# A change to a kernel

A Trainium2 kernel in Tile. Each change is traced through the code before it is run; then its result is given, and at the end why.

## The inputs

From the reference program:

~~~python
D_MODEL = 1024
BATCH = 1
SEQ = 512
DEPTH = 2
CTX_LEN = 256
GRID_W = 64
HEAD_DIM = 64
MIX_DIM = D_MODEL
NORM_EPS = 1e-6
RWKV_HEADS = D_MODEL // 4 // HEAD_DIM
RWKV_DIM = RWKV_HEADS * HEAD_DIM
RWKV_W_LORA = 64
RWKV_A_LORA = 64
RWKV_G_LORA = 128
RWKV_COLS = 3 * RWKV_DIM + 2 * RWKV_W_LORA + 2 * RWKV_A_LORA + RWKV_G_LORA
RWKV_GN_EPS = 64e-5
MLA_HEADS = D_MODEL // 2 // HEAD_DIM
MLA_NOPE = 64
MLA_ROPE = 32
MLA_V = HEAD_DIM
MLA_QK = MLA_NOPE + MLA_ROPE
MLA_Q_RANK = D_MODEL // 2
MLA_KV_RANK = D_MODEL // 4
MLA_DIM = MLA_HEADS * MLA_V
MLA_COLS = MLA_Q_RANK + MLA_KV_RANK + MLA_ROPE
Q_BLOCK = 128
ROPE_BASE = 10000.0
MLSTM_HEADS = D_MODEL // 4 // HEAD_DIM
MLSTM_QK = HEAD_DIM // 2
MLSTM_V = HEAD_DIM
MLSTM_DIM = MLSTM_HEADS * MLSTM_V
MLSTM_CHUNK = 64
GATE_SOFTCAP = 15.0
MLSTM_COLS = 2 * MLSTM_HEADS * MLSTM_QK + 2 * MLSTM_DIM + 4 * MLSTM_HEADS
IN_COLS = RWKV_COLS + MLA_COLS + MLSTM_COLS
FFN_HIDDEN = -(-8 * D_MODEL // (3 * 256)) * 256
~~~

The reference program's inputs, by name, type and shape:

~~~text
x: float32 [1, 512, 1024]
c: float32 [1, 1024]
ctx: float32 [1, 256, 1024]
c_ctx: float32 [1024]
mod_w: float32 [2, 1024, 6144]
mod_b: float32 [2, 6144]
norm1_g: float32 [2, 1024]
norm2_g: float32 [2, 1024]
w_in: float32 [2, 1024, 2736]
w_out: float32 [2, 1024, 1024]
ffn_w_in: float32 [2, 1024, 5632]
ffn_w_out: float32 [2, 2816, 1024]
rwkv_mu: float32 [2, 1152]
rwkv_w0: float32 [2, 2, 256]
rwkv_w2: float32 [2, 2, 64, 256]
rwkv_a0: float32 [2, 2, 256]
rwkv_a2: float32 [2, 2, 64, 256]
rwkv_g2: float32 [2, 128, 256]
rwkv_k_k: float32 [2, 256]
rwkv_k_a: float32 [2, 256]
rwkv_r_k: float32 [2, 4, 64]
rwkv_ln_g: float32 [2, 256]
rwkv_ln_b: float32 [2, 256]
mla_q_norm_g: float32 [2, 512]
mla_w_uq: float32 [2, 512, 768]
mla_kv_norm_g: float32 [2, 256]
mla_w_ukv: float32 [2, 256, 1024]
mla_q_qknorm_g: float32 [2, 96]
mla_k_qknorm_g: float32 [2, 96]
mlstm_conv_w: float32 [2, 3, 256]
mlstm_conv_b: float32 [2, 256]
mlstm_i_b: float32 [2, 2, 4]
mlstm_f_b: float32 [2, 2, 4]
mlstm_norm_g: float32 [2, 256]
~~~

## The kernel

This version passes the check below. Parts that the changes do not touch are left out, as marked.

~~~python
import math
from contextlib import ExitStack
import numpy as np
import concourse.bass as bass
import concourse.tile as tile
from concourse import mybir
from concourse._compat import with_exitstack
F32 = mybir.dt.float32
F32R = mybir.dt.float32r
I32 = mybir.dt.int32
AF = mybir.ActivationFunctionType
ALU = mybir.AluOpType
AX = mybir.AxisListType
PSUM = bass.MemoryType.PSUM
DRAM = bass.MemoryType.DRAM
P = 128
D = 1024
KD = D // P
TL, TC = 512, 256
T = TL + TC
NT = T // P
DEPTH = 2
FH = 2816
KF = FH // P
PARTS = (8, 7, 7)
EPS = 1e-6
GN_EPS = 64e-5
CDEC = 0.5 * math.exp(-0.5)
QK_SCALE = 96.0 ** -0.5
MAGIC = float(0x5F3759DF)
N_IN = 22
COLS = {}
# ... lines 33 to 38 left out
N_COL = _n
MOD_PE = [m for k in range(KD) for m in (k, KD + k)]
MOD_DVE = [(0, m) for m in range(16, 48)] + [(1, m) for m in range(48)]
def constants():
# ... lines 43 to 58 left out
    c["c_maskn"] = np.tile(-0.5 * (s > t), (2, 1)).astype(f)
    lev = [(s // l == t // l) & (s % l < l // 2) & (t % l >= l // 2) for l in (32, 64)]
    c["c_lev"] = np.tile(np.stack(lev, 1), (2, 1, 1)).astype(f)
    c["c_id16"] = np.tile(np.eye(16, dtype=f)[None], (P, 1, 1))
# ... lines 63 to 65 left out
    c["c_r64"] = np.tile((np.arange(256) % 64 != 0).astype(f), (P, 1))
# ... lines 67 to 76 left out
def pack(inp):
# ... lines 78 to 80 left out
    def cm(w, width=P):
        *b, K, M = w.shape
        w = w.reshape(*b, K // P, P, M // width, width)
        n = len(b)
        return np.ascontiguousarray(w.transpose(*range(n), n + 2, n + 1, n, n + 3))
    def km(w):
        *b, K, M = w.shape
        n = len(b)
        return np.ascontiguousarray(w.reshape(*b, K // P, P, M).transpose(*range(n), n + 1, n, n + 2))
    o["xT"] = km(np.concatenate([a["x"][0], a["ctx"][0]], 0).T)
    o["cT"] = km(np.stack([a["c"][0], a["c_ctx"]], 1))
    mw = a["mod_w"]
    o["mod_p"] = cm(mw[0])[MOD_PE]
    o["mod_d"] = np.stack([np.ascontiguousarray(mw[l, :, m * P:m * P + P].T) for l, m in MOD_DVE])
    o["cB"] = np.broadcast_to(np.stack([a["c"][0], a["c_ctx"]], 0), (P, 2, D)).copy()
# ... lines 96 to 101 left out
    def heads(v, axis):
        s = v.shape
        v = v.reshape(*s[:axis], 2, 2, 64, *s[axis + 1:])
        return np.swapaxes(v, axis, axis + 1).reshape(s)
    wo = a["w_out"]
    o["w_out"] = cm(np.concatenate([heads(wo[:, :256], 1), wo[:, 256:]], 1))
    fi = cm(a["ffn_w_in"])
    o["ffn_in"] = np.ascontiguousarray(np.stack([fi[:, :KF], fi[:, KF:]], 2))
# ... lines 110 to 113 left out
    o["w2"] = a["rwkv_w2"].reshape(DEPTH, P, 256)
    o["a2"] = a["rwkv_a2"].reshape(DEPTH, P, 256)
    o["g2"] = np.ascontiguousarray(heads(a["rwkv_g2"], 2))
    col = lambda v: v.reshape(DEPTH, -1, P).transpose(0, 2, 1)
    vec = {"g1": a["norm1_g"], "g2": a["norm2_g"], "mu": a["rwkv_mu"], "w0": a["rwkv_w0"], "a0": a["rwkv_a0"],
           "kk": a["rwkv_k_k"], "ka": a["rwkv_k_a"], "rk": a["rwkv_r_k"], "lng": heads(a["rwkv_ln_g"], 1),
           "lnb": heads(a["rwkv_ln_b"], 1), "qn": a["mla_q_norm_g"], "kvn": a["mla_kv_norm_g"], "cw": a["mlstm_conv_w"],
           "cb": a["mlstm_conv_b"], "mn": a["mlstm_norm_g"]}
    o["cols"] = np.ascontiguousarray(np.concatenate([col(vec[n]) for n in COLS], 2).transpose(1, 0, 2))
    o["mod_b"] = np.ascontiguousarray(col(a["mod_b"]).transpose(1, 0, 2))
# ... lines 124 to 133 left out
def trunk(ctx, tc, I, out, dbg=None):
    nc = tc.nc
    pe, ve, ac, gp, sp = nc.tensor, nc.vector, nc.scalar, nc.gpsimd, nc.sync
    cst = ctx.enter_context(tc.tile_pool(name="cst", bufs=1))
    wp = ctx.enter_context(tc.tile_pool(name="wp", bufs=2))
    hp = ctx.enter_context(tc.tile_pool(name="hp", bufs=8))
    sm = ctx.enter_context(tc.tile_pool(name="sm", bufs=2))
    dr = ctx.enter_context(tc.tile_pool(name="dr", bufs=1, space=DRAM))
    def dump(name, ap):
        if dbg is not None and name in dbg:
            gp.dma_start(out=dbg[name], in_=ap)
    def const(name, pool=None):
        t = (pool or cst).tile(list(I[name].shape), F32, name=name, tag=name, bufs=1)
        sp.dma_start(out=t, in_=I[name])
        return t
    cT = const("cT")
# ... lines 150 to 153 left out
    ident, flip = idj[:, 0], idj[:, 1]
    ones1, hsel = sel[:, 0:1], sel[:, 1:3]
    rows = const("rows")
    kbs = const("c_kb")
# ... lines 158 to 164 left out
    one128 = cst.tile([P, P], F32, name="one128")
    gp.memset(one128, 1.0)
    idr = cst.tile([P, P], F32R, name="idr")
    ac.activation(idr, ident, AF.Copy)
    def col(l, name, j=0, n=1):
        a = COLS[name][0] + j
        return cols[:, l, a:a + n]
    def rsqrt(dst, src, w, tag):
        t = sm.tile([P, 24], F32, name="nwt" + tag, bufs=1)[:, :w]
        ve.tensor_scalar(dst.bitcast(I32), src.bitcast(I32), 1, None, ALU.logical_shift_right)
        ve.tensor_scalar(dst.bitcast(I32), dst.bitcast(I32), -1.0, MAGIC, ALU.mult, ALU.add)
        for _ in range(3):
            ve.tensor_tensor(t, dst, dst, ALU.mult)
            ve.scalar_tensor_tensor(t, t, -0.5, src, ALU.mult, ALU.mult)
            ve.scalar_tensor_tensor(dst, t, 1.5, dst, ALU.add, ALU.mult)
    def split(hi, lo, src):
        ac.activation(hi, src, AF.Copy)
        return ve.tensor_tensor(lo, src, hi.bitcast(F32), ALU.subtract)
    def weight(src, k, m):
        raw = wp.tile([P, 1024], F32, name="wr", bufs=2)[:, :k * m].rearrange("p (k m) -> p k m", m=m)
        hi = wp.tile([P, 1024], F32R, name="wh", bufs=2)[:, :k * m].rearrange("p (k m) -> p k m", m=m)
        lo = wp.tile([P, 1024], F32R, name="wl", bufs=2)[:, :k * m].rearrange("p (k m) -> p k m", m=m)
        sp.dma_start(out=raw, in_=src)
        split(hi, lo, raw)
        return hi, lo
    def pages(n, order=None):
        t = {k: hp.tile([P, 2, T], F32R, name="hpage") for k in order or range(n)}
        return [(t[k][:, 0], t[k][:, 1]) for k in range(n)]
    def mm3(o, a, b, start, stop):
        pe.matmul(o, a[0], b[0], start=start, stop=False)
        pe.matmul(o, a[0], b[1], start=False, stop=False)
        pe.matmul(o, a[1], b[0], start=False, stop=stop)
    KORD = (0, 1, 6, 7, 2, 3, 4, 5)
    def spans(nt):
        return ((0, TL), (TL, nt)) if nt > TL else ((0, nt),)
    def gemm(pool, parts, act, ranges, order=None):
        kl = [(h, lo, j, k0 + j) for h, lo, k0 in parts for j in order or range(h.shape[1])]
        for a, b in ranges:
            ps = pool.tile([P, 512], F32, name="gm")[:, :b - a]
            for i, (h, lo, j, k) in enumerate(kl):
                for n, (x, y) in enumerate(((h, 0), (h, 1), (lo, 0))):
                    pe.matmul(ps, x[:, j], act[k][y][:, a:b], start=(i == 0 and n == 0),
                              stop=(i == len(kl) - 1 and n == 2))
            yield ps, a, b
    sc = cst.tile([P, KD, 2], F32, name="sc")
    ac.activation(sc, cT, AF.Tanh, scale=0.5)
    ve.scalar_tensor_tensor(sc, sc, 1.0, cT, ALU.add, ALU.mult)
    ve.tensor_scalar(sc, sc, 0.5, None, ALU.mult)
    mods = [cst.tile([P, 48, 2], F32, name=f"mod{l}") for l in range(DEPTH)]
    gains = [cst.tile([P, 2, KD, 2], F32, name=f"gain{l}") for l in range(DEPTH)]
    def mod_pe(k, wk, bufs, pool):
        ps = pool.tile([P, 512], F32, name="mps")[:, :4].rearrange("p (m s) -> p m s", s=2)
        for i in range(2):
            w = wk.tile([P, KD, P], F32, name="wm", bufs=bufs)
            sp.dma_start(out=w, in_=I["mod_p"][2 * k + i])
            for j in range(KD):
                pe.matmul(ps[:, i], w[:, j], sc[:, j], start=(j == 0), stop=(j == KD - 1))
        m = slice(k, k + KD + 1, KD)
        ve.tensor_tensor(mods[0][:, m], ps, modb[:, 0, m].unsqueeze(2).to_broadcast([P, 2, 2]), ALU.add)
        gain(0, 0, k, k + 1)
    def silu_rows(wk):
        cb = wk.tile([P, 2, D], F32, name="cB", bufs=1)
        t = wk.tile([P, 2, D], F32, name="cT2", bufs=1)
        sp.dma_start(out=cb, in_=I["cB"])
        ac.activation(t, cb, AF.Tanh, scale=0.5)
        for s in range(2):
            ve.scalar_tensor_tensor(cb[:, s], t[:, s], 1.0, cb[:, s], ALU.add, ALU.mult)
        return cb, t
    def mod_dve(l, m, cb, t, wk, bufs):
        w = wk.tile([P, D], F32, name="wm", bufs=bufs)
        sp.dma_start(out=w, in_=I["mod_d"][MOD_DVE.index((l, m))])
        for s in ((1, 0) if l == 0 or m < 16 else (0,)):
            ve.tensor_tensor_reduce(out=t[:, s], in0=w, in1=cb[:, s], scale=0.5, scalar=modb[:, l, m:m + 1],
                                    op0=ALU.mult, op1=ALU.add, accum_out=mods[l][:, m, s:s + 1])
    def gain(l, which, a=0, b=KD):
        n = 1 if l == DEPTH - 1 and which == 1 else 2
        s = mods[l][:, 24 * which + 8 + a:24 * which + 8 + b, :n]
        g = col(l, ("g1", "g2")[which], a, b - a).unsqueeze(2).to_broadcast([P, b - a, n])
        ve.scalar_tensor_tensor(gains[l][:, which, a:b, :n], s, 1.0, g, ALU.add, ALU.mult)
    def norm_stat(ss, X, k, a, b, tmp):
        sq = tmp.tile([P, 512], F32, name="sq")[:, :b - a]
        ac.activation(sq, X[:, k, a:b], AF.Square)
        w = (b - a) // P
        for n in range(w):
            pe.matmul(ss[:, n:n + 1], sq[:, n * P:(n + 1) * P], ones1, start=(k == 0 and n == 0),
                      stop=(k == KD - 1 and n == w - 1))
    def norm_apply(l, which, X, h, ss, a, b, tmp, pm):
        s, w = int(a >= TL), (b - a) // P
        rs = sm.tile([P, 8], F32, name="rs")[:, :w]
        ms = sm.tile([P, 8], F32, name="ms")[:, :w]
        ve.tensor_scalar(ms, ss[:, :w], 1.0 / D, EPS, ALU.mult, ALU.add)
        rsqrt(rs, ms, w, "n")
        bc = pm.tile([P, 512], F32, name="psm")[:, :b - a]
        for n in range(w):
            pe.matmul(bc[:, n * P:(n + 1) * P], rs[:, n:n + 1].to_broadcast([P, P]), ident, start=True, stop=True)
        for k in range(KD):
            u = tmp.tile([P, 512], F32, name="hu", bufs=3)[:, :b - a]
            ve.tensor_tensor(u, X[:, k, a:b], bc, ALU.mult)
            ac.activation(u, u, AF.Identity, bias=mods[l][:, 24 * which + k, s:s + 1],
                          scale=gains[l][:, which, k, s:s + 1])
            split(h[k][0][:, a:b], h[k][1][:, a:b], u)
    def stat_banks(pm, n):
        return [pm.tile([P, 512], F32, name=f"ss{i}", bufs=1) for i in range(n)]
    zs = [dr.tile([N_IN - 8, P, T], F32, name=f"zs{l}") for l in range(DEPTH)]
    ktd = dr.tile([8, 96, T], F32, name="ktd")
    qtd = dr.tile([8, 96, T], F32, name="qtd")
    xs = dr.tile([P, KD, TL], F32, name="xs")
    def in_weight(l, m):
        return [(*weight(I["w_in"][l, m], KD, P), 0)]
    def pads(z):
        for i in (0, 513, 770):
            gp.memset(z[:, i:i + 1], 0.0)
    def shift(t, z, u, c, n):
        e = 769 if n > TL else 512
        ve.tensor_tensor(u[:, :e], z[:, 0:e], z[:, 2:e + 2], ALU.add)
        for a, b in ((0, TL), (TL, n)):
            if b > a:
                o = a + (a > 0)
                i = ve.scalar_tensor_tensor(t[:, a:b], u[:, o:o + b - a], c, t[:, a:b], ALU.mult, ALU.add)
        return i
    ORDER = ((4, 5, 0, 1, 2, 3), (5, 4, 3, 2, 1, 0))
    WK = [(p, j, slice(64 * j, 64 * j + 64), slice(64 - 64 * j, 128 - 64 * j)) for p in range(2) for j in range(2)]
    def joint(a0, a1):
        return bass.AP(tensor=a0.tensor, offset=a0.offset,
                       ap=[list(a0.ap[0]), [a1.offset - a0.offset, 2]] + [list(x) for x in a0.ap[1:]])
    def rwkv_in(l, ctx_out, h, rp, rq, tp, pm, pc, each):
        nt = T if ctx_out else TL
        der = rp.tile([P, 24], F32, name="der")
        mu = col(l, "mu", 0, 9)
# ... lines 294 to 297 left out
        vt, yt = (rp.tile([P, 2, T], F32, name=n) for n in ("vt", "yt"))
        rr, kx, kk = (rq.tile([P, 2, T], F32, name=n) for n in ("rr", "kx", "kk"))
        wa = [q.tile([P, T], F32, name="wa") for q in (rp, rq)]
        vx = tp.tile([P, 2, T], F32, name="vx", bufs=1)
        dst = [rr[:, 0], rr[:, 1], kx[:, 0], kx[:, 1], vx[:, 0], vx[:, 1], *wa]
        for m in (2, 3, 6, 7, 4, 5, 0, 1):
            n = nt if m in (0, 1) else T
            z = tp.tile([P, 772], F32, name="zp")
            pads(z)
            t = dst[m]
            for ps, a, b in gemm(pc, in_weight(l, m), h, spans(n)):
                o = 1 if a == 0 else 2
                ac.activation(z[:, a + o:b + o], ps, AF.Copy)
                ac.activation(t[:, a:b], ps, AF.Copy, scale=der[:, m:m + 1])
            u = tp.tile([P, 772], F32, name="zu")
# ... lines 313 to 316 left out
        ssk = pm.tile([P, 512], F32, name="psm")[:, :24].rearrange("p (n h) -> p n h", h=4)
        for p in range(2):
            sq = tp.tile([P, 772], F32, name="zu")
            ac.activation(sq[:, :T], kx[:, p], AF.Square, scale=col(l, "kk", p))
            for n in range(NT):
                pe.matmul(ssk[:, n, 2 * p:2 * p + 2], sq[:, n * P:(n + 1) * P], hsel, start=True, stop=True)
        ks = rp.tile([P, 24], F32, name="ks")
        kr = rp.tile([P, 24], F32, name="kr")
        ve.tensor_scalar(ks, ssk.rearrange("p n h -> p (n h)"), 1e-24, None, ALU.max)
        rsqrt(kr, ks, 24, "r")
        krr = tp.tile([P, 772], F32, name="zu")[:4, :T]
        for a, b in ((0, 4), (4, 6)):
            pk = pm.tile([P, 512], F32, name="psm")
# ... lines 330 to 332 left out
        for p in range(2):
            for a, b in ((0, 512), (512, T)):
                bc = pm.tile([P, 512], F32, name="psm")[:, :b - a]
                pe.matmul(bc, hrow[:, p], krr[:, a:b], start=True, stop=True)
                ve.scalar_tensor_tensor(kk[:, p, a:b], kx[:, p, a:b], col(l, "kk", p), bc, ALU.mult, ALU.mult)
        vt = vt[:, :, :].rearrange("p a (n b) -> p (a n) b", b=256)
        for n in range(NT):
            ps = pm.tile([P, 512], F32, name="psm")
# ... lines 341 to 344 left out
        bs = rp.tile([P, NT, 4], F32, name="bs")
        psb = pm.tile([P, 512], F32, name="psm")[:, :24].rearrange("p (n h) -> p n h", h=4)
        for p in range(2):
            rk = tp.tile([P, 772], F32, name="zu")
            ve.scalar_tensor_tensor(rk[:, :nt], rr[:, p, :nt], col(l, "rk", p), kx[:, p, :nt], ALU.mult, ALU.mult)
            for n in range(nn):
                pe.matmul(psb[:, n, 2 * p:2 * p + 2], rk[:, n * P:(n + 1) * P], hsel, start=True, stop=True)
        ve.tensor_copy(bs[:, :nn], psb[:, :nn])
        yt = yt[:, :, :].rearrange("p a (c b) -> p (a c) b", b=P)
        return rr, kx, kk, vt, yt, wa, bs, der
    def rwkv_scan(l, ctx_out, data, wk, pm, pc):
        rr, kx, kk, vt, yt, wa, bs, der = data
        hw = wk.tile([P, 8], F32, name="hw", bufs=1)
        ve.tensor_scalar(hw, cols[:, l, COLS["w0"][0]:COLS["a0"][1]], 0.5, None, ALU.mult)
        lora = wk.tile([P, 2, 256], F32, name="lora", bufs=1)
        for i, n in enumerate(("w2", "a2")):
            sp.dma_start(out=lora[:, i], in_=I[n][l])
        seen = set()
        S = wk.tile([P, 2, 2, 64], F32, name="st")
        gp.memset(S, 0.0)
        flat = lambda ap: ap.rearrange("p a b -> p (a b)")
        el = lambda: wk.tile([P, 2, 2, P], F32, name="el", bufs=4)
        q64 = lambda n, **k: wk.tile([P, 2, 2, 2, 64], F32, name=n, **k)
        f8 = lambda t: t[:, :, :, :, :].rearrange("p d a c b -> p (d a c) b")
        flat8 = lambda t: t[:, :, :, :, :].rearrange("p d a c b -> p (d a c b)")
        ps512 = lambda: pm.tile([P, 512], F32, name="psm")
        v8 = lambda t: t.rearrange("p (q b) -> p q b", b=64)
        b8 = lambda m: m.unsqueeze(1).to_broadcast([P, 8, 64])
        def prep(nd, has_y):
            tok = [slice(n * P, (n + 1) * P) for n in nd]
            both = lambda t: joint(t[:, :, tok[0]], t[:, :, tok[1]])
            def lowrank(i):
                t = el()
                ps = [ps512()[:, :256].rearrange("p (a t) -> p a t", a=2) for d in range(2)]
                for p in range(2):
                    for d in range(2):
                        hr = slice(64 * d, 64 * d + 64)
                        pe.matmul(ps[d][:, p], lora[hr, i, p * P:(p + 1) * P], wa[i][hr, tok[d]], start=True, stop=True)
                for d in range(2):
                    for p in range(2):
                        c = 4 * i + 2 * d + p
                        ac.activation(t[:, d, p], ps[d][:, p], AF.Tanh, scale=0.5, bias=hw[:, c:c + 1])
                return t
            th = lowrank(0)
            gp.tensor_scalar(th, th, 1.0, None, ALU.add)
            ta = lowrank(1)
            cs = el()
# ... lines 392 to 394 left out
            ex = wk.tile([P, 2, 2, 2, 65], F32, name="ex", bufs=1)
            gp.memset(joint(ex[:, 0, :, :, 0], ex[:, 1, :, :, 64]), 1.0)
            winc = joint(ex[:, 0, :, :, 1:65], ex[:, 1, :, :, 0:64])
            wexc = joint(ex[:, 0, :, :, 0:64], ex[:, 1, :, :, 1:65])
# ... lines 399 to 401 left out
            wl = wk.tile([P, 2, 2, 2], F32, name="wl", bufs=2)
# ... lines 403 to 413 left out
            pr = wk.tile([P, 2, 2, 2, 2, 64], F32, name="pr")
            kb = wk.tile([P, 2, 2, 2, 2, 64], F32, name="kb", bufs=1)
# ... lines 416 to 435 left out
            U = q64("ntr")
            ve.tensor_tensor(f8(U), pnv, b8(maskn), ALU.mult)
            nq = 2 if has_y else 1
            av = wk.tile([P, 2, 2, 2, 2, 64], F32, name="av", bufs=1)
            ar = wk.tile([P, 2, 2, 2, 2, 64], F32, name="ar")
# ... lines 441 to 454 left out
            kt = wk.tile([P, 2, 2, 2, 2, 64], F32, name="kt")
# ... lines 456 to 463 left out
            vu = wk.tile([P, 2, 2, 2, 2, 64], F32, name="vu")
# ... lines 465 to 476 left out
            tb = lambda: wk.tile([P, 16, 2, 16], F32, name="tb")
# ... lines 478 to 481 left out
            N = wk.tile([P, 16, 16], F32, name="nb", bufs=1)
            X = wk.tile([P, 16, 16], F32, name="xb", bufs=1)
# ... lines 484 to 488 left out
            tm = wk.tile([P, 512], F32, name="iz", bufs=1)
# ... lines 490 to 495 left out
            W = wk.tile([P, 8, 8], F32, name="wb", bufs=1)
# ... lines 497 to 502 left out
            MT, M = q64("imt"), q64("im")
# ... lines 504 to 508 left out
            def each(x, y):
                o = pm.tile([P, 512], F32, name="inv")
                for q, (d, p, c) in enumerate(dpc):
                    a, b = (x, y) if not isinstance(x, tuple) else (x[d], y[d])
                    for j in range(2):
                        hr = slice(64 * j, 64 * j + 64)
                        pe.matmul(v8(o)[hr, q], a[hr, d, p, c], b[hr, d, p, c], start=True, stop=True)
                return o
            pz = each(U, M)
            Z = q64("iz", bufs=1)
# ... lines 519 to 524 left out
            Z = q64("iz", bufs=1)
# ... lines 526 to 532 left out
        def scan(nd, has_y, pr, ar, kt, vu, x1, mf, wl):
# ... lines 534 to 537 left out
            for e in range(2):
                cd = (e, 1 - e)
                pA = pc.tile([P, 2, 2, 2, 64], F32, name="pA")
                pB = pc.tile([P, 2, 2, 2, 64], F32, name="pB")
                for d, p, j, hr in dpj:
                    pe.matmul(pA[hr, 0, d, p], pr[hr, d, p, cd[d], 0], S[hr, d, p], start=True, stop=True)
                xsb = wk.tile([P, 2, 2, 64], F32, name="xsb", bufs=1)
# ... lines 545 to 552 left out
                S2 = wk.tile([P, 2, 2, 64], F32, name="st")
# ... lines 554 to 567 left out
                S = S2
# ... lines 569 to 572 left out
    def rwkv_post(l, ctx_out, data, y, wk, pm):
        rr, kx, kk, vt, yt, wa, bs, der = data
        nn = (T if ctx_out else TL) // P
        g2 = wk.tile([P, 256], F32, name="g2", bufs=1)
        sp.dma_start(out=g2, in_=I["g2"][l])
        n_ = nn * P
        z = wk.tile([P, 772], F32, name="gz", bufs=1)
        pads(z)
        sp.dma_start(out=z[:, 1:513], in_=zs[l][0, :, 0:512])
# ... lines 582 to 587 left out
        u = wk.tile([P, 772], F32, name="gu", bufs=1)
# ... lines 589 to 592 left out
        half = lambda: wk.tile([P, 256], F32, name="ph", bufs=3)
        st = wk.tile([P, 3, NT, 4], F32, name="pst", bufs=1)
# ... lines 595 to 606 left out
        for n in range(nn):
# ... lines 608 to 614 left out
            py = pm.tile([P, 512], F32, name="psm")
            pgt = pm.tile([P, 512], F32, name="psm")
# ... lines 617 to 629 left out
    LAT_ONLY = (8, 9, 10, 11, 12, 16, 20, 21)
    def in_rest(l, ctx_out, h, krt, wk, pool):
        for m in (15, 13, 14, 9, 10, 11, 12, 16, 17, 18, 19, 20, 21, 8):
            n = TL if (not ctx_out and m in LAT_ONLY) else T
            for ps, a, b in gemm(pool, in_weight(l, m), h, spans(n)):
                z = wk.tile([P, 512], F32, name="ze", bufs=1)[:, :b - a]
# ... lines 636 to 639 left out
                pt = pool.tile([P, 512], F32, name="gm")[:, :(b - a) // P * 48].rearrange("p (n c) -> p n c", c=48)
# ... lines 641 to 643 left out
    def page(wk, l, m, n, tag, **kw):
        t = wk.tile([P, 772], F32, name=tag, **kw)[:, :n]
        sp.dma_start(out=t, in_=zs[l][m - 8, :, :n])
        return t
    def mla_up(l, ctx_out, wk, pm, krt):
        nq = T if ctx_out else TL
        qkg, rope = const("qkg", wk), const("c_rope", wk)
        def latent(tiles, gname, n, tag):
            ss = pm.tile([P, 512], F32, name="ss", bufs=1)[:, :8]
            nn, K = n // P, len(tiles)
            parts = pages(K)
            for j, m in enumerate(tiles):
                z = page(wk, l, m, n, "lz")
                sq = wk.tile([P, 772], F32, name="lz")[:, :n]
# ... lines 658 to 665 left out
            ms = wk.tile([P, 8], F32, name="ms")[:, :nn]
            rs = wk.tile([P, 8], F32, name=f"rs{tag}", bufs=1)[:, :nn]
# ... lines 668 to 670 left out
        def up(act, wt, n, M):
            ps = pm.tile([P, 512], F32, name="up")[:, :M]
            for k in range(len(act)):
                mm3(ps, [x[:, n * P:(n + 1) * P] for x in act[k]], wt[k], k == 0, k == len(act) - 1)
            return ps
        def up_weight(name, K, a, b):
            wt = []
            for k in range(0, K, 2):
                hi, lo = weight(I[name][l, :, k:k + 2, a:b], 2, b - a)
                wt += [(hi[:, i], lo[:, i]) for i in range(2)]
            return wt
        rt = wk.tile([P, 2, 4, 64], F32, name="rt", bufs=1)
# ... lines 683 to 688 left out
        def rotate(dst, src, i, n, H):
            if n >= 4:
                ve.tensor_tensor(dst, src, rows[:, l, 32 * i:32 * i + 32].unsqueeze(1).to_broadcast([P, H, 32]),
                                 ALU.mult)
                return
            b = wk.tile([P, 4, 32], F32, name="rb")
            for a in range(2):
                ve.tensor_tensor(b[:, :H, 16 * a:16 * a + 16], src[:, :, 16 - 16 * a:32 - 16 * a],
                                 rt[:, i, n, 32 + 16 * a:48 + 16 * a].unsqueeze(1).to_broadcast([P, H, 16]), ALU.mult)
            ve.tensor_tensor(dst, src, rt[:, i, n, 0:32].unsqueeze(1).to_broadcast([P, H, 32]), ALU.mult)
            ve.tensor_tensor(dst, dst, b[:, :H], ALU.add)
        def by_channel(src, H, dst, n, h0):
            for a in range(0, H, 4):
                ps = pm.tile([P, 512], F32, name="bc")
                for h in range(4):
                    pe.transpose(ps[:96, h * P:(h + 1) * P], src[:, a + h], ident)
                t = wk.tile([96, 4, P], F32, name="stg", bufs=3)
                ac.activation(t, ps[:96, :512].rearrange("p (h b) -> p h b", b=P), AF.Copy)
                sp.dma_start(out=dst[h0 + a:h0 + a + 4, :, n * P:(n + 1) * P].rearrange("h c t -> c h t"), in_=t)
        kn_ = lambda: wk.tile([P, 8, 96], F32, name="kn", bufs=4)
        sq_ = lambda: wk.tile([P, 512], F32, name="ksq")
        ckv, rkv = latent((13, 14), "kvn", T, "kv")
        kr2 = wk.tile([P, NT, 32], F32, name="kr2", bufs=1)
        ks = wk.tile([P, NT], F32, name="ks1", bufs=1)
        sq = sq_()[:, :NT * 32].rearrange("p (n c) -> p n c", c=32)
# ... lines 714 to 719 left out
        for n in range(NT):
            ps = up(ckv, wt, n, 512)
            st = wk.tile([P, 2, 8], F32, name="qst")
# ... lines 723 to 733 left out
        V = [[hp.tile([P, 2, T], F32R, name="hpage")[:, :, :].rearrange("p a (n b) -> p (a n) b", b=256)
# ... lines 735 to 743 left out
        cq, rq = latent((9, 10, 11, 12), "qn", nq, "q")
        for a in range(2):
            wt = up_weight("uq", 4, 384 * a, 384 * a + 384)
            for n in range(nq // P):
                ps = up(cq, wt, n, 384)
                st = wk.tile([P, 2, 8], F32, name="qst")
# ... lines 750 to 757 left out
                qr = wk.tile([P, 4, 32], F32, name="qr")
# ... lines 759 to 762 left out
    def mla_attend(l, ctx_out, y, V, wk, pm):
        nq = T if ctx_out else TL
        psum = lambda: pm.tile([P, 512], F32, name="mx")
        qkg = const("qkg", wk)
        def load(h):
            r = []
            for src, i, n in ((ktd, 1, T), (qtd, 0, nq)):
                t = wk.tile([96, T], F32, name="kq", bufs=2)[:, :n]
                sp.dma_start(out=t, in_=src[h, :, :n])
                hi, lo = (wk.tile([97, T], F32R, name=f"k{i}{j}")[:, :n] for j in range(2))
# ... lines 773 to 779 left out
        def maxima(kq, q0, q1, k0):
            kh, kl, qh, ql = kq
            mx = wk.tile([P, 4, 2], F32, name="mx")
            mr = wk.tile([P, 4], F32R, name="mr")
# ... lines 784 to 797 left out
        def attend(h, kq, q0, q1, k0):
            kh, kl, qh, ql = kq
            w, qs = (q1 - q0) * P, slice(q0 * P, q1 * P)
            po = pm.tile([P, 512], F32, name="po", bufs=1)
            acc = wk.tile([P, 512], F32, name="acc")
            kts = range(k0 // P, NT)
            for kt in kts:
                ks = slice(kt * P, (kt + 1) * P)
                ps = pm.tile([P, 512], F32, name="st")[:, :w]
# ... lines 807 to 809 left out
                e = acc if kt == kts[0] else wk.tile([P, 512], F32, name="pe", bufs=3)
                ac.activation(e[:, :w], ps, AF.Exp, scale=QK_SCALE)
                th = wk.tile([P, 512], F32R, name="pth")
                tl = wk.tile([P, 512], F32R, name="ptl")
# ... lines 814 to 823 left out
            r = wk.tile([P, 512], F32, name="rden", bufs=1)
# ... lines 825 to 832 left out
        def run(g):
            if g is not None:
                next(g, None)
# ... lines 836 to 851 left out
    def gates(l, krt, Q, wk, pool):
        psum = lambda: pool.tile([P, 512], F32, name="gm")
        room = [wk.tile([P, 512], F32, name="el", bufs=4) for _ in range(3)]
        used = [0, 0, 0]
        def small(i, *s):
            n = math.prod(s)
            t = room[i][:, used[i]:used[i] + n]
            used[i] += n
            if len(s) == 1:
                return t
            names = "abcd"[:len(s)]
            return t.rearrange(f"p ({' '.join(names)}) -> p {' '.join(names)}", **dict(zip(names, s)))
        cap = small(0, NT, 16)
        ve.tensor_tensor(cap, krt[:, :, 32:48], rows[:, l, 64:80].unsqueeze(1).to_broadcast([P, NT, 16]), ALU.add)
        ac.activation(cap, cap, AF.Tanh, scale=1.0 / 15)
        c5 = cap.rearrange("p n (d g h) -> p n g d h", d=2, g=2)
        G = small(0, NT, 2, 8)
# ... lines 869 to 873 left out
        ac.activation(l4, l4, AF.Ln, bias=1.0)
# ... lines 875 to 877 left out
        st = small(0, 2, NT, 8)
# ... lines 879 to 885 left out
        R = NT * 8
# ... lines 887 to 895 left out
        row = sm.tile([1, 3 * R], F32, name="grow", bufs=1)
# ... lines 897 to 903 left out
        mi = sm.tile([P, 1], F32, name="gmi", bufs=1)[:R]
# ... lines 905 to 922 left out
    def mlstm(l, ctx_out, y, wk, pm, Q):
        nt = T if ctx_out else TL
        tri, qsel = const("c_tri", wk), const("c_qsel", wk)
        cwh = wk.tile([P, 8], F32, name="cwh", bufs=1)
        qk = []
        for j in range(2):
            n = nt if j == 0 else T
            z = wk.tile([P, 772], F32, name="mz", bufs=3)
# ... lines 931 to 936 left out
            t = wk.tile([P, 772], F32, name="mz", bufs=3)
            ac.activation(t[:, :e], z[:, 1:1 + e], AF.Identity, scale=col(l, "cw", 2 + j), bias=col(l, "cb", j))
            ve.scalar_tensor_tensor(t[:, :e], z[:, 0:e], col(l, "cw", j), t[:, :e], ALU.mult, ALU.add)
            ve.scalar_tensor_tensor(t[:, :e], z[:, 2:2 + e], col(l, "cw", 4 + j), t[:, :e], ALU.mult, ALU.add)
# ... lines 941 to 945 left out
            o = wk.tile([P, T], F32, name=f"mqk{j}", bufs=1)
# ... lines 947 to 952 left out
        kt = wk.tile([P, NT, P], F32, name="mkt", bufs=1)
        va = wk.tile([P, NT, 4, 65], F32, name="mva", bufs=1)
        gp.memset(va[:, :, :, 64:65], 1.0)
        vz = [page(wk, l, 18 + j, T, "mz", bufs=3) for j in range(2)]
        for n in range(NT):
            ps = pm.tile([P, 512], F32, name="psm")
# ... lines 959 to 963 left out
        hs = wk.tile([P, NT, 256], F32, name="hs", bufs=1)
        seen = set()
        C = []
        for d in range(2):
            c = wk.tile([P, 4, 65], F32, name=f"C{d}", bufs=1)
            gp.memset(c, 0.0)
            C.append(c)
        def chunk(d, i, n):
            has_y = ctx_out or n < 4
            tok = slice(n * P, (n + 1) * P)
            c4 = slice(4 * d, 4 * d + 4)
            pbn = pm.tile([P, 512], F32, name="psm")
            pb = pbn[:, :P]
            sb = wk.tile([P, 4, 32], F32, name="sb", bufs=1)
            gp.tensor_copy(sb, Q[:, 2, i, c4].unsqueeze(2).to_broadcast([P, 4, 32]))
            pe.matmul(pb, sb[:, :, :].rearrange("p h b -> p (h b)"), ident, start=True, stop=True)
            end = P - 1 if d == 0 else 0
            so = wk.tile([P, 1], F32, name="so")
            ve.tensor_copy(so, pb[:, end:end + 1])
            if has_y:
                qd = wk.tile([P, P], F32, name="qd")
                ve.tensor_tensor(qd, q[:, tok], pb, ALU.mult)
                pss = pm.tile([P, 512], F32, name="psm")
                pbg = pm.tile([P, 512], F32, name="psm")
                qz = wk.tile([P, 4, P], F32, name="m4", bufs=3)
                gp.tensor_tensor(qz, q[:, tok].unsqueeze(1).to_broadcast([P, 4, P]),
                                 qsel[:, :].unsqueeze(2).to_broadcast([P, 4, P]), ALU.mult)
                pe.matmul(pss, k[:, tok], qz[:, :, :].rearrange("p h t -> p (h t)"), start=True, stop=True)
                for h in range(4):
                    cl = slice(h * P, (h + 1) * P)
                    pe.matmul(pbg[:, cl], Q[:, 0, i, 4 * d + h:4 * d + h + 1].to_broadcast([P, P]), ident,
                              start=True, stop=True)
                s = wk.tile([P, 4, P], F32, name="m4", bufs=3)
                ve.tensor_tensor(s, pss.rearrange("p (h t) -> p h t", t=P),
                                 tri[:, d].unsqueeze(1).to_broadcast([P, 4, P]), ALU.mult)
                x = wk.tile([P, 4, P], F32, name="m4", bufs=3)
# ... lines 1000 to 1005 left out
                pe.matmul(pn.rearrange("p h b -> p (h b)"), qd, C[d][:, :, :].rearrange("p h b -> p (h b)"),
                          start=True, stop=False)
                for h in range(4):
                    pe.matmul(pn[:, h], x[:, h], va[:, n, h], start=False, stop=(h == 3))
                r = wk.tile([P, 4, 1], F32, name="mr")
# ... lines 1011 to 1015 left out
                if n in seen:
                    t = wk.tile([P, 4, 64], F32, name="m1")
                    ve.tensor_tensor(t, pn[:, :, 0:64], rb, ALU.mult)
                    gp.tensor_tensor(hv, hv, t, ALU.add)
                else:
                    seen.add(n)
# ... lines 1022 to 1024 left out
            kd = wk.tile([P, 4, 32], F32, name="kd4", bufs=1)
            gp.tensor_tensor(kd, kt[:, n].rearrange("p (h b) -> p h b", b=32),
                             Q[:, 3, i, c4].unsqueeze(2).to_broadcast([P, 4, 32]), ALU.mult)
            pc = pm.tile([P, 512], F32, name="psm")[:, :260].rearrange("p (h b) -> p h b", b=65)
            pe.matmul(pc.rearrange("p h b -> p (h b)"), kd[:, :, :].rearrange("p h b -> p (h b)"),
                      va[:, n].rearrange("p h b -> p (h b)"), start=True, stop=True)
            cl = wk.tile([P, 4, 65], F32, name="cl", bufs=1)
            ve.tensor_tensor(cl, pc, qsel[:, :].unsqueeze(2).to_broadcast([P, 4, 65]), ALU.mult)
# ... lines 1033 to 1037 left out
        st = wk.tile([P, 2, 24], F32, name="mst", bufs=1)
        ng = wk.tile([P, 2], F32, name="ng", bufs=1)
# ... lines 1040 to 1046 left out
        for n in range(nn):
            sq = wk.tile([P, 256], F32, name="m1")
            ac.activation(sq, hs[:, n], AF.Square)
            ve.tensor_reduce(st[:, 0, 4 * n:4 * n + 4], sq[:, :].rearrange("p (h b) -> p h b", b=64), AX.X, ALU.add)
        w = 4 * nn
        ve.tensor_scalar(st[:, 0, :w], st[:, 0, :w], 1.0 / 64, EPS, ALU.mult, ALU.add)
        rsqrt(st[:, 1, :w], st[:, 0, :w], w, "m")
        for n in range(nn):
            hv = hs[:, n].rearrange("p (h b) -> p h b", b=64)
            ve.tensor_tensor(hv, hv, st[:, 1, 4 * n:4 * n + 4].unsqueeze(2).to_broadcast([P, 4, 64]), ALU.mult)
            ps = pm.tile([P, 512], F32, name="psm")
# ... lines 1058 to 1060 left out
            for j in range(2):
                ve.tensor_tensor(y[:, 6 + j, tok], ps[:, j * P:(j + 1) * P], so[j][:, tok], ALU.mult)
    def residual(l, which, X, m, ps, a, b):
        s = int(a >= TL)
        return ve.scalar_tensor_tensor(X[:, m, a:b], ps, mods[l][:, 24 * which + 16 + m, s:s + 1], X[:, m, a:b],
                                       ALU.mult, ALU.add)
    def xload(pool, l):
        X = pool.tile([P, KD, T], F32, name="X", bufs=1)
        if l == 0:
            for k in range(KD):
                sp.dma_start(out=X[:, k], in_=I["xT"][:, k])
        else:
            for k in range(KD):
                sp.dma_start(out=X[:, k, :TL], in_=xs[:, k])
        return X
    def pool(name, bufs=2, side="left", space=None):
        kw = {"space": space} if space is not None else {"side": side}
        return tc.tile_pool(name=name, bufs=bufs, **kw)
    early = ExitStack()
    xm = early.enter_context(pool("xm"))
    with pool("x0") as xp, pool("p0", 2, space=PSUM) as pm:
        X = xload(xp, 0)
        h = pages(KD)
        ss = stat_banks(pm, 2)
        for k in range(KD):
            for r, (a, b) in enumerate(spans(T)):
                norm_stat(ss[r], X, k, a, b, xp)
        for k in range(KD):
            mod_pe(k, xp, 8, pm)
        for r, (a, b) in enumerate(spans(T)):
            norm_apply(0, 0, X, h, ss[r], a, b, xp, pm)
    cb, t = silu_rows(xm)
    todo = [(0, m) for m in range(16, 48)] + [(1, m) for m in range(48)]
    def mod_some(n, wk, bufs, ins):
        with tc.issue_after(ins.ins):
            for _ in range(min(n, len(todo))):
                mod_dve(*todo.pop(0), cb, t, wk, bufs)
    for l in range(DEPTH):
        ctx_out = l < DEPTH - 1
        nt = T if ctx_out else TL
        krt = sm.tile([P, NT, 48], F32, name="krt", bufs=1)
        Q = sm.tile([P, 5, NT, 8], F32, name="Q", bufs=1)
        rstack, mstack = ExitStack(), ExitStack()
        rp = rstack.enter_context(pool(f"rp{l}", 1, "right"))
        with pool(f"pm{l}", 2, space=PSUM) as pm, pool(f"pc{l}", 1, space=PSUM) as pc, \
                pool(f"pt{l}", 2, space=PSUM) as pgm, pool(f"rq{l}", 1, "right") as rq:
            with pool(f"tp{l}") as tp:
                data = rwkv_in(l, ctx_out, h, rp, rq, tp, pm, pgm, lambda i: mod_some(3 if l == 0 else 0, xm, 4, i))
            early.close()
            with pool(f"rg{l}") as wk:
                rwkv_scan(l, ctx_out, data, wk, pm, pc)
                in_rest(l, ctx_out, h, krt, wk, pgm)
                gates(l, krt, Q, wk, pgm)
        y = mstack.enter_context(pool(f"y{l}", 1)).tile([P, KD, T], F32, name="y")
        with ExitStack() as st:
            psb = st.enter_context(pool(f"pb{l}", 3, space=PSUM))
            wm = st.enter_context(pool(f"ml{l}"))
            with pool(f"po{l}", 2, "right") as wk:
                rwkv_post(l, ctx_out, data, y, wk, psb)
            rstack.close()
            mlstm(l, ctx_out, y, wm, psb, Q)
            with pool(f"mu{l}") as wk, pool(f"pu{l}", 2, space=PSUM) as pm:
                V = mla_up(l, ctx_out, wk, pm, krt)
            with pool(f"ma{l}") as wk, pool(f"pa{l}", 2, space=PSUM) as pm:
                mla_attend(l, ctx_out, y, V, wk, pm)
        dump(f"y{l}", y[:, :, :nt])
        with ExitStack() as st:
            X = xload(st.enter_context(pool(f"x{l + 1}", 1, "right")), l)
            tmp = st.enter_context(pool(f"ft{l}", 2, "right"))
            pgm = st.enter_context(pool(f"pf{l}", 4, space=PSUM))
            pm = st.enter_context(pool(f"ps{l}", 2, space=PSUM))
            if l == 0:
                cb, t = silu_rows(tmp)
            yh = pages(KD, KORD)
            for k in KORD:
                split(yh[k][0][:, :nt], yh[k][1][:, :nt], y[:, k, :nt])
            mstack.close()
            fp = st.enter_context(pool(f"f{l}", 2, "right"))
            def add(which, get, act, order, each, after=None):
                if after is not None:
                    rng = spans(nt) if nt > TL else ((0, 256), (256, 512))
                    ss = stat_banks(pm, 2)
                    last = KD - 2
                else:
                    last = KD
                for m in range(last):
                    for ps, a, b in gemm(pgm, get(m), act, spans(nt), order):
                        i = residual(l, which, X, m, ps, a, b)
                        if after is not None:
                            for r, (a2, b2) in enumerate(rng):
                                if a <= a2 < b:
                                    norm_stat(ss[r], X, m, a2, b2, tmp)
                    each(m, i)
                if after is None:
                    return
                tail = [(m, get(m)) for m in range(last, KD)]
                gain(*after)
                hn = None
                for r, (a, b) in enumerate(rng):
                    for m, w in tail:
                        for ps, _, _ in gemm(pgm, w, act, ((a, b),), order):
                            residual(l, which, X, m, ps, a, b)
                            norm_stat(ss[r], X, m, a, b, tmp)
                    if hn is None:
                        hn = pages(KD)
                    norm_apply(*after, X, hn, ss[r], a, b, tmp, pm)
                return hn
            h = add(0, lambda m: [(*weight(I["w_out"][l, m], KD, P), 0)], yh, KORD, lambda m, i: None, (l, 1))
            dump(f"xm{l}", X[:, :, :nt])
            k0 = 0
            for part, size in enumerate(PARTS):
                hid = []
                for j in range(k0, k0 + size):
                    wg = [(*weight(I["ffn_in"][l, j, 0], KD, P), 0)]
                    wu = [(*weight(I["ffn_in"][l, j, 1], KD, P), 0)]
                    hh = fp.tile([P, 2, T], F32R, name="hid", bufs=PARTS[0])
                    for (pgt, a, b), (pup, _, _) in zip(gemm(pgm, wg, h, spans(nt)), gemm(pgm, wu, h, spans(nt))):
                        t2 = fp.tile([P, 512], F32, name="ft")[:, :b - a]
                        ac.activation(t2, pgt, AF.Tanh, scale=0.5)
                        ve.scalar_tensor_tensor(t2, t2, 1.0, pgt, ALU.add, ALU.mult)
                        ve.scalar_tensor_tensor(t2, t2, 0.5, pup, ALU.mult, ALU.mult)
                        hl = split(hh[:, 0, a:b], hh[:, 1, a:b], t2)
                    hid.append((hh[:, 0], hh[:, 1]))
                    mod_some(2, tmp, 3, hl)
                def done(m, ins):
                    if l == DEPTH - 1 and part == len(PARTS) - 1:
                        sp.dma_start(out=out[:, m], in_=X[:, m, :TL])
                    elif part < 2:
                        mod_some(1, tmp, 3, ins)
                last = part == len(PARTS) - 1 and l + 1 < DEPTH
                if last:
                    mod_some(len(todo), tmp, 3, hl)
                h2 = add(1, lambda m: [(*weight(I["ffn_out"][l, m, :, k0:k0 + size], size, P), 0)], hid, None, done,
                         (l + 1, 0) if last else None)
                k0 += size
            h = h2
            dump(f"x{l}", X[:, :, :nt])
            if l + 1 < DEPTH:
                for k in range(KD):
                    sp.dma_start(out=xs[:, k], in_=X[:, k, :TL])
def kernel(**inputs):
    import concourse.bacc as bacc
# ... lines 1203 to 1205 left out
    ins = {n: nc.dram_tensor(f"in_{n}", a.shape, mybir.dt.from_np(a.dtype), kind="ExternalInput").ap()
           for n, a in arrays.items()}
    out = nc.dram_tensor("out_0", (P, KD, TL), F32, kind="ExternalOutput").ap()
    with tile.TileContext(nc, schedule_with_timeline_sim=True) as tc:
        trunk(tc, ins, out)
    r = run_bass_kernel_spmd(nc, [{f"in_{n}": a for n, a in arrays.items()}], core_ids=[0])
    o = r.results[0]["out_0"]
    return np.ascontiguousarray(o.transpose(1, 0, 2).reshape(D, TL).T).reshape(1, TL, D)
~~~

## The check

Each version is built for the chip and then run in the instruction-level simulator with its race detector on. The run must end, and the outputs must be finite and agree with the reference within bounds. A version can fail by a data race, a semaphore race, a deadlock, NaN or inf, wrong values, a read of memory that it has not written, or a refusal by the build. The simulator fills memory that was never written with NaN and refuses most reads of bytes that still belong to an earlier tile. Tile gives a tile its slot at its first write; tiles of one tag take their slots in the order in which the code first writes them, while other ready work may be reordered; a deadlock over slots is found when the kernel is built.

## Change 1, to the kernel above

~~~diff
--- before.py
+++ after.py
@@ -216,12 +216,13 @@
         ps = pool.tile([P, 512], F32, name="mps")[:, :4].rearrange("p (m s) -> p m s", s=2)
         for i in range(2):
             w = wk.tile([P, KD, P], F32, name="wm", bufs=bufs)
-            sp.dma_start(out=w, in_=I["mod_p"][2 * k + i])
+            md = sp.dma_start(out=w, in_=I["mod_p"][2 * k + i])
             for j in range(KD):
                 pe.matmul(ps[:, i], w[:, j], sc[:, j], start=(j == 0), stop=(j == KD - 1))
         m = slice(k, k + KD + 1, KD)
         ve.tensor_tensor(mods[0][:, m], ps, modb[:, 0, m].unsqueeze(2).to_broadcast([P, 2, 2]), ALU.add)
         gain(0, 0, k, k + 1)
+        return md
     def silu_rows(wk):
         cb = wk.tile([P, 2, D], F32, name="cB", bufs=1)
         t = wk.tile([P, 2, D], F32, name="cT2", bufs=1)
@@ -241,15 +242,18 @@
         s = mods[l][:, 24 * which + 8 + a:24 * which + 8 + b, :n]
         g = col(l, ("g1", "g2")[which], a, b - a).unsqueeze(2).to_broadcast([P, b - a, n])
         ve.scalar_tensor_tensor(gains[l][:, which, a:b, :n], s, 1.0, g, ALU.add, ALU.mult)
-    def norm_stat(ss, X, k, a, b, tmp):
-        sq = tmp.tile([P, 512], F32, name="sq")[:, :b - a]
-        ac.activation(sq, X[:, k, a:b], AF.Square)
+    def norm_stat(acc, X, k, a, b, tmp, en):
+        if k == 0:
+            ac.activation(acc[:, a:b], X[:, k, a:b], AF.Square)
+        else:
+            sq = tmp.tile([P, 512], F32, name="sq")[:, :b - a]
+            ac.activation(sq, X[:, k, a:b], AF.Square)
+            en.tensor_tensor(acc[:, a:b], acc[:, a:b], sq, ALU.add)
+    def norm_scale(acc, a, b, pm):
         w = (b - a) // P
+        ss = pm.tile([P, 512], F32, name="ss", bufs=1)
         for n in range(w):
-            pe.matmul(ss[:, n:n + 1], sq[:, n * P:(n + 1) * P], ones1, start=(k == 0 and n == 0),
-                      stop=(k == KD - 1 and n == w - 1))
-    def norm_apply(l, which, X, h, ss, a, b, tmp, pm):
-        s, w = int(a >= TL), (b - a) // P
+            pe.matmul(ss[:, n:n + 1], acc[:, a + n * P:a + n * P + P], ones1, start=True, stop=True)
         rs = sm.tile([P, 8], F32, name="rs")[:, :w]
         ms = sm.tile([P, 8], F32, name="ms")[:, :w]
         ve.tensor_scalar(ms, ss[:, :w], 1.0 / D, EPS, ALU.mult, ALU.add)
@@ -257,14 +261,14 @@
         bc = pm.tile([P, 512], F32, name="psm")[:, :b - a]
         for n in range(w):
             pe.matmul(bc[:, n * P:(n + 1) * P], rs[:, n:n + 1].to_broadcast([P, P]), ident, start=True, stop=True)
-        for k in range(KD):
-            u = tmp.tile([P, 512], F32, name="hu", bufs=3)[:, :b - a]
-            ve.tensor_tensor(u, X[:, k, a:b], bc, ALU.mult)
-            ac.activation(u, u, AF.Identity, bias=mods[l][:, 24 * which + k, s:s + 1],
-                          scale=gains[l][:, which, k, s:s + 1])
-            split(h[k][0][:, a:b], h[k][1][:, a:b], u)
-    def stat_banks(pm, n):
-        return [pm.tile([P, 512], F32, name=f"ss{i}", bufs=1) for i in range(n)]
+        return bc
+    def norm_page(l, which, X, h, bc, k, a, b, tmp):
+        s = int(a >= TL)
+        u = tmp.tile([P, 512], F32, name="hu", bufs=3)[:, :b - a]
+        ve.tensor_tensor(u, X[:, k, a:b], bc, ALU.mult)
+        ac.activation(u, u, AF.Identity, bias=mods[l][:, 24 * which + k, s:s + 1],
+                      scale=gains[l][:, which, k, s:s + 1])
+        split(h[k][0][:, a:b], h[k][1][:, a:b], u)
     zs = [dr.tile([N_IN - 8, P, T], F32, name=f"zs{l}") for l in range(DEPTH)]
     ktd = dr.tile([8, 96, T], F32, name="ktd")
     qtd = dr.tile([8, 96, T], F32, name="qtd")
@@ -1064,32 +1068,35 @@
         s = int(a >= TL)
         return ve.scalar_tensor_tensor(X[:, m, a:b], ps, mods[l][:, 24 * which + 16 + m, s:s + 1], X[:, m, a:b],
                                        ALU.mult, ALU.add)
-    def xload(pool, l):
-        X = pool.tile([P, KD, T], F32, name="X", bufs=1)
-        if l == 0:
-            for k in range(KD):
+    def xload(X, l):
+        for k in range(KD):
+            if l == 0:
                 sp.dma_start(out=X[:, k], in_=I["xT"][:, k])
-        else:
-            for k in range(KD):
+            else:
                 sp.dma_start(out=X[:, k, :TL], in_=xs[:, k])
-        return X
     def pool(name, bufs=2, side="left", space=None):
         kw = {"space": space} if space is not None else {"side": side}
         return tc.tile_pool(name=name, bufs=bufs, **kw)
     early = ExitStack()
     xm = early.enter_context(pool("xm"))
     with pool("x0") as xp, pool("p0", 2, space=PSUM) as pm:
-        X = xload(xp, 0)
+        X = xp.tile([P, KD, T], F32, name="X", bufs=1)
+        acc = xp.tile([P, T], F32, name="acc", bufs=1)
         h = pages(KD)
-        ss = stat_banks(pm, 2)
+        for k in range(3):
+            mod_pe(k, xp, 12, pm)
+        xload(X, 0)
         for k in range(KD):
-            for r, (a, b) in enumerate(spans(T)):
-                norm_stat(ss[r], X, k, a, b, xp)
+            for a, b in spans(T):
+                norm_stat(acc, X, k, a, b, xp, ve)
+        bcs = [(norm_scale(acc, a, b, pm), a, b) for a, b in spans(T)]
         for k in range(KD):
-            mod_pe(k, xp, 8, pm)
-        for r, (a, b) in enumerate(spans(T)):
-            norm_apply(0, 0, X, h, ss[r], a, b, xp, pm)
-    cb, t = silu_rows(xm)
+            if k >= 3:
+                md = mod_pe(k, xp, 12, pm)
+            for bc, a, b in bcs:
+                norm_page(0, 0, X, h, bc, k, a, b, xp)
+    with tc.issue_after(md.ins):
+        cb, t = silu_rows(xm)
     todo = [(0, m) for m in range(16, 48)] + [(1, m) for m in range(48)]
     def mod_some(n, wk, bufs, ins):
         with tc.issue_after(ins.ins):
@@ -1105,7 +1112,7 @@
         with pool(f"pm{l}", 2, space=PSUM) as pm, pool(f"pc{l}", 1, space=PSUM) as pc, \
                 pool(f"pt{l}", 2, space=PSUM) as pgm, pool(f"rq{l}", 1, "right") as rq:
             with pool(f"tp{l}") as tp:
-                data = rwkv_in(l, ctx_out, h, rp, rq, tp, pm, pgm, lambda i: mod_some(3 if l == 0 else 0, xm, 4, i))
+                data = rwkv_in(l, ctx_out, h, rp, rq, tp, pm, pgm, lambda i: mod_some(2 if l == 0 else 0, xm, 4, i))
             early.close()
             with pool(f"rg{l}") as wk:
                 rwkv_scan(l, ctx_out, data, wk, pm, pc)
@@ -1125,7 +1132,9 @@
                 mla_attend(l, ctx_out, y, V, wk, pm)
         dump(f"y{l}", y[:, :, :nt])
         with ExitStack() as st:
-            X = xload(st.enter_context(pool(f"x{l + 1}", 1, "right")), l)
+            xp = st.enter_context(pool(f"x{l + 1}", 1, "right"))
+            X = xp.tile([P, KD, T], F32, name="X")
+            xload(X, l)
             tmp = st.enter_context(pool(f"ft{l}", 2, "right"))
             pgm = st.enter_context(pool(f"pf{l}", 4, space=PSUM))
             pm = st.enter_context(pool(f"ps{l}", 2, space=PSUM))
@@ -1139,7 +1148,7 @@
             def add(which, get, act, order, each, after=None):
                 if after is not None:
                     rng = spans(nt) if nt > TL else ((0, 256), (256, 512))
-                    ss = stat_banks(pm, 2)
+                    acc = tmp.tile([P, T], F32, name="acc", bufs=1)
                     last = KD - 2
                 else:
                     last = KD
@@ -1147,25 +1156,25 @@
                     for ps, a, b in gemm(pgm, get(m), act, spans(nt), order):
                         i = residual(l, which, X, m, ps, a, b)
                         if after is not None:
-                            for r, (a2, b2) in enumerate(rng):
-                                if a <= a2 < b:
-                                    norm_stat(ss[r], X, m, a2, b2, tmp)
+                            norm_stat(acc, X, m, a, b, tmp, gp)
                     each(m, i)
                 if after is None:
                     return
                 tail = [(m, get(m)) for m in range(last, KD)]
                 gain(*after)
                 hn = None
-                for r, (a, b) in enumerate(rng):
+                for a, b in rng:
                     for m, w in tail:
                         for ps, _, _ in gemm(pgm, w, act, ((a, b),), order):
                             residual(l, which, X, m, ps, a, b)
-                            norm_stat(ss[r], X, m, a, b, tmp)
+                            norm_stat(acc, X, m, a, b, tmp, ve)
                     if hn is None:
                         hn = pages(KD)
-                    norm_apply(*after, X, hn, ss[r], a, b, tmp, pm)
+                    bc = norm_scale(acc, a, b, pm)
+                    for k in range(KD):
+                        norm_page(*after, X, hn, bc, k, a, b, tmp)
                 return hn
-            h = add(0, lambda m: [(*weight(I["w_out"][l, m], KD, P), 0)], yh, KORD, lambda m, i: None, (l, 1))
+            h = add(0, lambda m: [(*weight(I["w_out"][l, m], KD, P), 0)], yh, KORD, lambda m, i: mod_some(1 if l == 0 else 0, tmp, 3, i), (l, 1))
             dump(f"xm{l}", X[:, :, :nt])
             k0 = 0
             for part, size in enumerate(PARTS):
~~~

### Trace

1. The diff by hunk.
 - `mod_pe` keeps its last `sp.dma_start` as `md` and returns it.
 - `norm_stat` now sums squares into an SBUF `acc`. `norm_scale` is new: tag `ss`, one PSUM buffer, and tag `psm`. `norm_page` is one k of the old apply loop. `stat_banks` goes.
 - `xload` takes a ready `X`.
 - The prologue runs `mod_pe` with 12 `wm` buffers, three before the X load and five inside the page loop. `silu_rows(xm)` sits in `tc.issue_after(md.ins)`.
 - The `rwkv_in` callback hands out 2 `mod_dve` items per call instead of 3.
 - `X` of the second phase is taken before `xload`.
 - `add` uses `acc`, with GpSimd adds in the main loop and VectorE adds in the tail.
 - The `w_out` call's `each` becomes `mod_some(1 if l == 0 else 0, tmp, 3, i)`.

2. Does `acc` hold a written value before it is read? For k = 0, `ac.activation(acc[:, a:b], ...)` writes 0:512 and 512:768. For k = 1 the add reads those ranges; k = 7 is the last. In `add`, m = 0 goes first over `spans(nt)`, so 0:768 is written for nt = 768. `last = KD - 2 = 6`, so the adds of m = 1..5 run on GpSimd, then those of m = 6, 7 on VectorE over `rng`. For nt = 512 the tail ranges (0,256),(256,512) lie within the written 0:512. All bytes are written under this name first, and every operand is an SBUF tensor, so GpSimd is legal. The dependency from GpSimd to VectorE runs through one tile, which Tile orders.

3. PSUM banks. Prologue: `mps` 2, `ss` 1, `psm` 2, which is 5 of 8. In `add`: `gm` 4, `ss` 1, `psm` 2, which is 7. `bcs` holds both `psm` buffers at once; the prologue asks for exactly two. The second `ss` waits for the `ms` read of the first, which depends on nothing later. No slot cycle.

4. `start=True` on each column of `ss`: does it damage earlier columns? The Trainium skill's PSUM page says that such a matmul clears only the bits over the bank, not the data. Each column is one complete product, with no later accumulate into it. Columns 0..3 survive, and VectorE reads `ss[:, :w]` after them.

5. `wm` in the prologue: 16 tiles of 4 KiB through 12 slots. Tile 12 (k = 6, i = 0) needs tile 0, whose matmuls belong to k = 0. `md` is tile 15 and waits for tile 3. `issue_after(md.ins)` binds only instructions on SP, namely the `cB` load, which nothing before `md` needs. No cycle. In the loop, `md` is always assigned, since k = 3..7 run.

6. Space. In x0: `X` 24 KiB, `acc` 3, `wm` 48, `sq` 4, `hu` 6, which is 85. With `hp` 48, `wp` 24 and `xm` 32 (`cB` 8, `cT2` 8, `wm` 16) that is 189 KiB, plus `cst` and `sm`, whose full lists are partly left out. About 19 KiB remains for small constants out of roughly 208, and the visible ones are each at most about 1 KiB. The total cannot be formed exactly; nothing visible overflows. Phase two grows by 3 KiB.

7. `norm_page` for k reads `mods[0][:, k]`, `gains[0][:, 0, k]` and `bc`. k = 0..2 are computed before the load, and k = 3..7 come from the `mod_pe` directly in front. Both spans are covered for every page. Written before read.

8. The queue `todo` is the remaining place: do the columns of `mods[0]` arrive before their readers? `todo` starts as (0,16)..(0,47), 32 entries, then 48 of layer 1. Readers in layer 0:
 - `residual(0, 0, ...)`: columns 16..23.
 - `gain(0, 1)`: `s = mods[l][:, 24 * which + 8 + a:24 * which + 8 + b, :n]`, columns 32..39.
 - `norm_page(0, 1, ...)`: bias columns 24..31.
 - `residual(0, 1, ...)`: columns 40..47.
 So 24 entries (16..39) must have been written before `gain(*after)`.

9. Count in the version before. The visible loop of `rwkv_in` has 8 trips, `for m in (2, 3, 6, 7, 4, 5, 0, 1)`; the line calling `each` is left out. `shift` returns one instruction per trip, which fits one call a trip. 8 × 3 = 24 gives columns 16..39, exactly what `gain(0, 1)` needs. The old `w_out` callback added nothing. The old code passing is consistent with that count.

10. Count after. `rwkv_in`: 8 × 2 = 16, columns 16..31. `w_out`: `each(m, i)` stands inside `for m in range(last)`, with `last = KD - 2 = 6` because `after` is (0, 1). First trip m = 0 pops (0,32), a middle trip m = 3 pops (0,35), the last m = 5 pops (0,37). m = 6 and 7 go through `tail`, whose loop has no `each`. Total 22, not 24: columns 16..37.

11. Does anything else write columns 38 and 39 before the reader? `mod_pe` writes `slice(k, k + KD + 1, KD)`, columns 0..15 only. After the main loop come `tail = [...]` and then `gain(*after)`. The next `mod_some` is in the `hid` loop of PARTS, after `add` has returned. So (0,38) and (0,39) are traced after `gain(0, 1)` has read them. Tile derives dependencies from trace order, so the later write is placed after that read.

12. Consequence. `mods[0]` is a `cst` tile that nothing fills as a whole, so columns 38 and 39 hold the simulator's NaN. `ve.scalar_tensor_tensor(gains[l][:, which, a:b, :n], s, 1.0, g, ...)` then makes gains for k = 6 and 7 NaN. `norm_page` scales pages 6 and 7 by them, and every `ffn_in` matmul contracts over those pages, so all of `hid` and X become NaN. The tile is partly written, so it already has its slot and the read builds.

13. Could the earlier columns also be late? `residual(0,0)` needs 16..23 and has 16..31 already. Columns 40..47 arrive in part 0: 22 + 2 × 8 = 38 entries, past 47. Layer 1 is drained by `mod_some(len(todo), ...)` before its use. Only 38 and 39 are missed.

14. Weighing. The accumulator, banks, slots and SP edge all close. The shortfall of two columns is present on every schedule, resting on one `each` call per trip in the left-out line; nine calls would make 24. The cause is a read of unwritten columns, and since the simulator supplies NaN there, the expected first sign is NaN in the gains and then in the output. The forecast is a failure by NaN, with the refused-read form as the nearest alternative.

Verdict before the run: it produces NaN or inf (chance of passing: 8 in 100).

### Result

The version read memory that it had not written, or went out of bounds.

~~~text
RuntimeError: Attempt to read data for sbuf tensor mod0_105 (id: 23) accessed memory that's partially uninitialized
~~~

## Trying a fix

Steps 10 and 11 found this. The message's `mod0_105` (id 23) is `mods[0]`, partly written. A repair owes `gain(0, 1)` two more queue entries; handing them out in the `w_out` callback keeps the lighter `rwkv_in` share. The left-out line likely calls `each` eight times.

~~~diff
--- before.py
+++ after.py
@@ -1175,5 +1175,6 @@
                         norm_page(*after, X, hn, bc, k, a, b, tmp)
                 return hn
-            h = add(0, lambda m: [(*weight(I["w_out"][l, m], KD, P), 0)], yh, KORD, lambda m, i: mod_some(1 if l == 0 else 0, tmp, 3, i), (l, 1))
+            h = add(0, lambda m: [(*weight(I["w_out"][l, m], KD, P), 0)], yh, KORD,
+                    lambda m, i: mod_some((2 if m < 2 else 1) if l == 0 else 0, tmp, 3, i), (l, 1))
             dump(f"xm{l}", X[:, :, :nt])
             k0 = 0
~~~

The callback now pops 2 + 2 + 1 + 1 + 1 + 1 = 8 entries, columns 32..39, all traced before `gain(*after)`. Layer 1 still pops none. The `wm` tag keeps 3 buffers, so space is unchanged; the `hid` loop already pops two per call from them. What remains is the inferred count of `each` calls and any fault that the refused read hid, such as one in the new accumulator. Chance of passing: 88 in 100.

The patched version passed the check.

The run confirms that eight pops suffice there; the patched version was not run on a chip. The patch cures the fault: the writes now precede the read. It gives up nothing of the change, but places one more queue entry in each of the first two `w_out` trips. By the same count `mod_some(2, ...)` just before `gain(*after)` would also serve; that was not run. The eight calls of `each` were a guess at a left-out line; the results bear it out.

## Why change 1 failed

The rule that decides is the check's: the simulator refuses most reads of memory that was never written, and this VectorE read of an SBUF tile is one of them. Tile orders accesses as the code writes them, so a producer written after its reader cannot supply it. Before the change, three pops a call in `rwkv_in` gave 24 entries, exactly enough. On a chip, gains for k = 6 and 7 would be made from leftover SBUF bytes, and FFN input pages 6 and 7 would be wrong.

The trace in hindsight. The cause was right but the predicted manner was not: the read itself was refused, before any NaN was reported.

Steps 10 and 11 decided it, given the count in step 9.

Step 14 is false where it says "the expected first sign is NaN in the gains". The first sign was the refused read, which step 14 held only as "the nearest alternative". Step 12's chain did not come about either: the run stopped, so "all of `hid` and X become NaN" was never reached.

Steps 9 and 10 rested on the left-out line that calls `each`. The results settle it if `rwkv_in` calls `each` c times and each call pops two entries: failure needs 2c + 6 < 24, so c is at most 8; the pass needs 2c + 8 of at least 24, so c is at least 8. Step 6's space total stayed open; the patched version, which changes one call and no tile, shows that it fits.

To carry over. When a change alters how many queued producer items each callback pops, count the pops up to each reader and compare with the highest index it reads, taking the callback's real trip count (here 6, not 8, because the tail has no `each`).
